# The last inverse level (level 32) of the mixer's A stage done in two head halves, and the output-weight splits interleaved with the first A tile on the scalar and vector engines

A Trainium2 kernel in raw Bass, reviewed for correctness before it was run.

## The reference

~~~python
import jax, jax.numpy as jnp
from jax import lax
import numpy as np
D_MODEL = 1024
BATCH = 1
SEQ = 2048
DEPTH = 1
CHUNK = 64
EPS = 1e-6
HG_WIDTH = D_MODEL // 2
HG_DK = 128
HG_DV = 128
HG_HEADS = HG_WIDTH // HG_DK
RW_WIDTH = D_MODEL - HG_WIDTH
RW_HEAD = 64
RW_HEADS = RW_WIDTH // RW_HEAD
RW_DECAY_LORA = 64
RW_A_LORA = 64
RW_GATE_LORA = 128
RW_GN_EPS = 64e-5
HG_COLS = 4 * HG_WIDTH
RW_COLS = 3 * RW_WIDTH + RW_DECAY_LORA + RW_A_LORA + RW_GATE_LORA
IN_COLS = HG_COLS + RW_COLS
D_FF = ((8 * D_MODEL // 3 + 255) // 256) * 256
kernel_name = 'hymba_hgrn2_rwkv7_hybrid_block'
def rmsnorm(x, w):
    xf = x.astype(jnp.float32)
    y = xf * lax.rsqrt(jnp.mean(xf * xf, axis=-1, keepdims=True) + EPS)
    return (y * w.astype(jnp.float32)).astype(x.dtype)
def token_shift(p):
    return jnp.pad(p[:, :-1], ((0, 0), (1, 0), (0, 0)))
def hgrn2_mixer(q, f_logit, i, g, lb, norm_w):
    B, T, _ = q.shape
    N = T // CHUNK
    f32 = jnp.float32
    qf = jax.nn.silu(q.astype(f32))
    fs = lb + (1.0 - lb) * jax.nn.sigmoid(f_logit.astype(f32))
    logf = jnp.log(fs)
    kf = 1.0 - fs
    vf = i.astype(f32)
    def blocks(z, d):
        return z.reshape(B, N, CHUNK, HG_HEADS, d).transpose(0, 3, 1, 2, 4)
    qb, kb, lb_ = blocks(qf, HG_DK), blocks(kf, HG_DK), blocks(logf, HG_DK)
    vb = blocks(vf, HG_DV)
    b = jnp.cumsum(lb_, axis=3)
    b_ref = b[:, :, :, CHUNK // 2:CHUNK // 2 + 1]
    b_last = b[:, :, :, -1:]
    scores = jnp.einsum('bhnik,bhnjk->bhnij', qb * jnp.exp(b - b_ref), kb * jnp.exp(b_ref - b))
    mask = jnp.tril(jnp.ones((CHUNK, CHUNK), dtype=bool))
    scores = jnp.where(mask, scores, 0.0)
    o = jnp.einsum('bhnij,bhnjv->bhniv', scores, vb)
    U = jnp.einsum('bhnck,bhncv->bhnkv', kb * jnp.exp(b_last - b), vb)
    chunk_decay = jnp.exp(b_last[:, :, :, 0])
    def step(S, inp):
        dec, u = inp
        return dec[..., None] * S + u, S
    S0 = jnp.zeros((B, HG_HEADS, HG_DK, HG_DV), f32)
    _, S_prev = lax.scan(step, S0, (jnp.moveaxis(chunk_decay, 2, 0), jnp.moveaxis(U, 2, 0)))
    S_prev = jnp.moveaxis(S_prev, 0, 2)
    o = o + jnp.einsum('bhnck,bhnkv->bhncv', qb * jnp.exp(b), S_prev)
    o = o * lax.rsqrt(jnp.mean(o * o, axis=-1, keepdims=True) + EPS)
    o = o.transpose(0, 2, 3, 1, 4).reshape(B, T, HG_WIDTH)
    o = o * norm_w.astype(f32) * jax.nn.silu(g.astype(f32))
    return o.astype(q.dtype)
def rwkv7_mixer(p, mix, w0, w2, a0, a2, g2, k_k, k_a, r_k, ln_w, ln_b):
    B, T, _ = p.shape
    f32 = jnp.float32
    dtype = p.dtype
    pf = p.astype(f32)
    pf = pf + (token_shift(pf) - pf) * mix.astype(f32)
    r, k, v, dw, da, dg = jnp.split(pf, [RW_WIDTH, 2 * RW_WIDTH, 3 * RW_WIDTH,
                                         3 * RW_WIDTH + RW_DECAY_LORA,
                                         3 * RW_WIDTH + RW_DECAY_LORA + RW_A_LORA], axis=-1)
    w = -jax.nn.softplus(-(w0.astype(f32) + jnp.tanh(dw) @ w2.astype(f32))) - 0.5
    decay = jnp.exp(-jnp.exp(w))
    a = jax.nn.sigmoid(a0.astype(f32) + da @ a2.astype(f32))
    g = jax.nn.sigmoid(dg) @ g2.astype(f32)
    def heads(z):
        return z.reshape(B, T, RW_HEADS, RW_HEAD)
    kk = heads(k * k_k.astype(f32))
    kk = kk / jnp.maximum(jnp.sqrt(jnp.sum(kk * kk, axis=-1, keepdims=True)), 1e-12)
    k = k * (1.0 + (a - 1.0) * k_a.astype(f32))
    rh, wh, kh, vh, ah = heads(r), heads(decay), heads(k), heads(v), heads(a)
    def step(S, inp):
        r_t, w_t, k_t, v_t, kk_t, a_t = inp
        sa = jnp.einsum('bhvk,bhk->bhv', S, -kk_t)
        S = S * w_t[:, :, None, :] + sa[..., None] * (kk_t * a_t)[:, :, None, :] \
            + v_t[..., None] * k_t[:, :, None, :]
        return S, jnp.einsum('bhvk,bhk->bhv', S, r_t)
    S0 = jnp.zeros((B, RW_HEADS, RW_HEAD, RW_HEAD), f32)
    xs = tuple(jnp.moveaxis(z, 1, 0) for z in (rh, wh, kh, vh, kk, ah))
    _, y = lax.scan(step, S0, xs)
    y = jnp.moveaxis(y, 0, 1)
    mu = jnp.mean(y, axis=-1, keepdims=True)
    var = jnp.mean(jnp.square(y - mu), axis=-1, keepdims=True)
    y = ((y - mu) * lax.rsqrt(var + RW_GN_EPS)).reshape(B, T, RW_WIDTH)
    y = y * ln_w.astype(f32) + ln_b.astype(f32)
    bonus = jnp.sum(rh * kh * r_k.astype(f32), axis=-1, keepdims=True) * vh
    y = (y + bonus.reshape(B, T, RW_WIDTH)) * g
    return y.astype(dtype)
def setup_inputs(seed: int = 0) -> dict:
    key = jax.random.key(seed)
    ks = jax.random.split(key, 24)
    f32 = jnp.float32
    nrm = lambda k, shape, s: jax.random.normal(k, shape, f32) * s
    return {
        'x': jax.random.normal(ks[0], (BATCH, SEQ, D_MODEL), f32),
        'norm1_w': 1.0 + nrm(ks[1], (DEPTH, D_MODEL), 0.05),
        'w_in': nrm(ks[2], (DEPTH, D_MODEL, IN_COLS), D_MODEL ** -0.5),
        'hg_lower_bounds': nrm(ks[3], (DEPTH + 1, HG_WIDTH), 0.1),
        'hg_norm_w': 1.0 + nrm(ks[4], (DEPTH, HG_WIDTH), 0.05),
        'rw_mix': jax.random.uniform(ks[5], (DEPTH, RW_COLS), f32),
        'rw_w0': jax.random.uniform(ks[6], (DEPTH, RW_WIDTH), f32, -5.0, -0.5),
        'rw_w2': nrm(ks[7], (DEPTH, RW_DECAY_LORA, RW_WIDTH), 0.1 * RW_DECAY_LORA ** -0.5),
        'rw_a0': nrm(ks[8], (DEPTH, RW_WIDTH), 0.5),
        'rw_a2': nrm(ks[9], (DEPTH, RW_A_LORA, RW_WIDTH), 0.5 * RW_A_LORA ** -0.5),
        'rw_g2': nrm(ks[10], (DEPTH, RW_GATE_LORA, RW_WIDTH), RW_GATE_LORA ** -0.5),
        'rw_k_k': 0.85 + nrm(ks[11], (DEPTH, RW_WIDTH), 0.05),
        'rw_k_a': 1.0 + nrm(ks[12], (DEPTH, RW_WIDTH), 0.05),
        'rw_r_k': nrm(ks[13], (DEPTH, RW_HEADS, RW_HEAD), 0.1),
        'rw_ln_w': 1.0 + nrm(ks[14], (DEPTH, RW_WIDTH), 0.05),
        'rw_ln_b': nrm(ks[15], (DEPTH, RW_WIDTH), 0.02),
        'w_out': nrm(ks[16], (DEPTH, D_MODEL, D_MODEL), D_MODEL ** -0.5),
        'norm2_w': 1.0 + nrm(ks[17], (DEPTH, D_MODEL), 0.05),
        'ffn_w1': nrm(ks[18], (DEPTH, D_MODEL, D_FF), D_MODEL ** -0.5),
        'ffn_w3': nrm(ks[19], (DEPTH, D_MODEL, D_FF), D_MODEL ** -0.5),
        'ffn_w2': nrm(ks[20], (DEPTH, D_FF, D_MODEL), D_FF ** -0.5),
        'final_norm_w': 1.0 + nrm(ks[21], (D_MODEL,), 0.05),
    }
def reference(x, norm1_w, w_in, hg_lower_bounds, hg_norm_w, rw_mix, rw_w0, rw_w2, rw_a0,
              rw_a2, rw_g2, rw_k_k, rw_k_a, rw_r_k, rw_ln_w, rw_ln_b, w_out, norm2_w,
              ffn_w1, ffn_w3, ffn_w2, final_norm_w):
    lbs = jnp.cumsum(jax.nn.softmax(hg_lower_bounds.astype(jnp.float32), axis=0), axis=0)
    for l in range(DEPTH):
        h = rmsnorm(x, norm1_w[l])
        proj = h @ w_in[l]
        q, f_logit, i, g = jnp.split(proj[..., :HG_COLS], 4, axis=-1)
        o_hg = hgrn2_mixer(q, f_logit, i, g, lbs[l], hg_norm_w[l])
        o_rw = rwkv7_mixer(proj[..., HG_COLS:], rw_mix[l], rw_w0[l], rw_w2[l], rw_a0[l], rw_a2[l],
                           rw_g2[l], rw_k_k[l], rw_k_a[l], rw_r_k[l], rw_ln_w[l], rw_ln_b[l])
        x = x + jnp.concatenate([o_hg, o_rw], axis=-1) @ w_out[l]
        h = rmsnorm(x, norm2_w[l])
        x = x + (jax.nn.silu(h @ ffn_w1[l]) * (h @ ffn_w3[l])) @ ffn_w2[l]
    return rmsnorm(x, final_norm_w)
_drawn_inputs = setup_inputs
def setup_inputs(seed=0):
    import zlib
    import numpy as np
    out = dict(_drawn_inputs(seed))
    spreads = {}
    factors = {'hg_lower_bounds': 8.0,
     'hg_norm_w': 2.844,
     'rw_w2': 8.0,
     'rw_k_k': 3.921,
     'rw_k_a': 2.761,
     'rw_ln_w': 3.086,
     'rw_ln_b': 7.759,
     'norm2_w': 2.686}
    for name, (base, spread) in spreads.items():
        noise = np.random.default_rng([zlib.crc32(name.encode()), seed]).standard_normal(out[name].shape)
        drawn = base * np.exp(spread * noise) if base else spread * noise
        out[name] = __import__('jax').numpy.asarray(drawn.astype(out[name].dtype))
    for name, factor in factors.items():
        out[name] = (out[name] * factor).astype(out[name].dtype)
    return out
~~~

## The kernel before

This version passed the check below.

Parts that the change does not touch are left out, as marked.

~~~python
from contextlib import ExitStack
import concourse.bass as bass
from concourse import mybir
F32 = mybir.dt.float32
F32R = mybir.dt.float32r
I32 = mybir.dt.int32
ALU = mybir.AluOpType
ACT = mybir.ActivationFunctionType
AX = mybir.AxisListType
P = 128
CHUNK = 64
BLOCK = 512
EPS = 1e-6
GN_EPS = 64e-5
SIGMOID_CAP = 1e18
KK_GUARD = 1e-24
LN_SCALE = 65536.0
HALF_LN_LN_SCALE = 0.5 * 16 * 0.6931471805599453
DECAY = 0.6065306597126334
ONE_SET = "natural_log_exp_and_others"
SILU_SET = "silu_and_others"
SQRT_SET = "sqrt_and_others"
# ... lines 23 to 43 left out
def make_masks(pool, consts, tri, made_by):
# ... lines 45 to 60 left out
    for i in range(6):
        L = 1 << i
# ... lines 63 to 78 left out
def project(nc, dims, consts, keep, A, S):
    D, T, W = dims["D"], dims["T"], dims["W"]
    KT = D // P
    HALVES = 2
    TH = T // HALVES
    NB = TH // BLOCK
    TILES = TH // P
    BT = BLOCK // P
    BC = BLOCK // CHUNK
    UNITS = W // P
    RW0 = 4 * W
    LORA0 = RW0 + 3 * W
    COL = dims["COL"]
    prm, ident, headsum = consts["prm"], consts["ident"], consts["headsum"]
    w_in = A["w_in"]
    with ExitStack() as ctx:
        def sb(name, shape, dt=F32):
            return ctx.enter_context(nc.sbuf_tensor("p_" + name, shape, dt))
        def sem(name):
            return ctx.enter_context(nc.semaphore("p_" + name))
# ... lines 99 to 117 left out
        bank = [ctx.enter_context(nc.psum_tensor(f"p_bank{i}", [P, BLOCK], F32)) for i in range(8)]
        K_, WD, AA, R_, SS, V_ = bank[0:6]
        F_, Q_, G_, I_ = bank[6], bank[7], bank[0], bank[1]
        DWDA, DG = bank[2], bank[3]
        TURN = [bank[4 + i][:, :].rearrange("p (a b) -> p a b", a=BT) for i in range(4)]
# ... lines 123 to 126 left out
        NPE = Stages(sem("norm_pe"), "turn0 turn1", ahead=2)
        NST = Stages(sem("norm_stat"), "square ln rstd", ahead=2)
        NSC = Stages(sem("norm_scale"), "scaled", ahead=2)
        NHI, NLO = Stages(sem("norm_hi"), "hi0 hi1", ahead=2), Stages(sem("norm_lo"), "lo0 lo1", ahead=2)
        WLA, WLD = Stages(sem("split_lora_hi"), "dwda dg"), Stages(sem("split_lora_lo"), "dwda dg")
        WRA, WRD = Stages(sem("split_rw_hi"), "k r v"), Stages(sem("split_rw_lo"), "k r v")
        WHA, WHD = Stages(sem("split_hg_hi"), "f q g i"), Stages(sem("split_hg_lo"), "f q g i")
        ULD = Stages(sem("rw_unit_cols"), "k_a omka", ahead=1)
        ULL = Stages(sem("rw_unit_lora"), "lora")
        LPE = Stages(sem("lora_pe"), "dwda dg", ahead=1)
        LACT = Stages(sem("lora_act"), "mixa expa copya mixg expg", ahead=1)
        LDVE = Stages(sem("lora_dve"), "pa a1 rec tanh pg g1 sdg", ahead=1)
        LPOOL = Stages(sem("lora_pool"), "ca sa cg sg", ahead=1)
        RPE = Stages(sem("rw_pe"), "k w a r ss v", ahead=1)
        RACT = Stages(sem("rw_act"), "mk ew ea sq lw sg la a mr pp qq px ee dd mv ln inv", ahead=1)
        RDVE = Stages(sem("rw_dve"), "k w1 a1 cs dm dx r rho mx v kappa rk kk alpha beta", ahead=1)
        RPOOL = Stages(sem("rw_pool"), "ck sk cr sr t kp cv sv ak", ahead=1)
        HPE = Stages(sem("hg_pe"), "f q g i", ahead=1)
        HACT = Stages(sem("hg_act"), "ef nf sf lf eq nq sq pp qq ee dd eg ng sg i", ahead=1)
        HDVE = Stages(sem("hg_dve"), "f1 kf cs dm q1 qs qt kt g1 gs", ahead=1)
        LSP, RSP, HSP = (Stages(sem(k + "_stored"), "s", ahead=1) for k in ("lora", "rw", "hg"))
# ... lines 148 to 560 left out
        def _(dve):
# ... lines 562 to 689 left out
            with dve.Fori(0, HALVES) as hf:
# ... lines 691 to 698 left out
                def lo(j, s):
                    n = hf * TILES + j * 2 + s
                    for i in range(2):
                        cols = (slice(None), slice(i * BT, (i + 1) * BT), bass.ds((j * 2 + s) * P, P))
                        dve.wait_ge(NHI.sem, NHI.at(n, f"hi{i}"))
                        split_lo(dve, hT[1][cols], TURN[2 * s + i], hT[0][cols]).then_inc(NLO.sem, NLO.one(f"lo{i}"))
                scale(0, 0)
                apart(dve, between["dve"])
# ... lines 707 to 752 left out
        def _(pool):
# ... lines 754 to 756 left out
            pool.wait_ge(loaded_c, 48)
            def carried(mm, c, own, n, before, after, full, name):
                pool.wait_ge(own.sem, own.at(n - 1, after))
                apart(pool, between["pool"])
                pool.tensor_copy(mm[:, 0:1], column(carry, c)).then_inc(own.sem, own.one(before))
                pool.wait_ge(full.sem, full.at(n, name))
                pool.wait_ge(own.sem, own.at(n, before))
                apart(pool, between["pool"])
                pool.tensor_copy(column(carry, c), mm[:, BLOCK:BLOCK + 1]).then_inc(own.sem, own.one(after))
            def rw_unit(hf, p):
                u = hf * UNITS + p
# ... lines 768 to 799 left out
def mix(nc, dims, consts, keep, A, S):
    D, T, W, COL = dims["D"], dims["T"], dims["W"], dims["COL"]
    KT = D // P
    NT = T // P
    NC = keep["NC"]
    H = W // 64
    U = W // P
    prm, ident, bd = consts["prm"], consts["ident"], consts["headsum"]
    lm, eye, mk, himask, headsel = (consts[k] for k in ("lm", "eye", "mk", "himask", "headsel"))
    LEVELS = (2, 4, 8, 16, 32)
    ZEROED = 8
    with ExitStack() as ctx:
        def sb(name, shape, dt=F32):
            return ctx.enter_context(nc.sbuf_tensor("m_" + name, shape, dt))
        def sem(name):
            return ctx.enter_context(nc.semaphore("m_" + name))
# ... lines 816 to 848 left out
        bank = [ctx.enter_context(nc.psum_tensor(f"m_bank{i}", [P, 512], F32)) for i in range(8)]
# ... lines 850 to 854 left out
        ldc, ldA, ldH, ldG, ldX = (sem("ld" + k) for k in "cAHGX")
        between = {k: sem("between_" + k) for k in ("sp", "pe", "dve")}
        ldW = [sem(f"ldW{k}") for k in range(KT)]
        stX, stH = sem("st_x"), sem("st_h")
        flat = [sc[1][:, c].rearrange("p h t -> p (h t)") for c in range(2)]
        flat += [hg_ch[:, 2 * i:2 * i + 2].rearrange("p u k t -> p (u k t)") for i in range(2)]
        stage = flat + [oh[:, :], hrow[:, :], xt[:, :], bk[1][:, :, :].rearrange("p c w -> p (c w)")]
        F3 = keep["L"][:, :].rearrange("p (u c) -> p u c", c=NC)
        setup = {k: sem("setup_" + k) for k in ("act", "dve")}
        APE = Stages(sem("a_pe"), "v bk0 bk1 bonus sc0 sc1 " + " ".join(f"y{l} z{l}" for l in LEVELS), ahead=2)
        AACT = Stages(sem("a_act"), "v0 v1 bk0 at00 at01 at10 at11 Y2 Y4 Y8 Y16 Y32a Y32b", ahead=2)
        ADVE = Stages(sem("a_dve"), "bk1 bon bv sc00 sc01 sc10 sc11 Pm Pi t P1a P1b T2 P2a P2b T4 P4a P4b T8 P8a P8b T16 pst pfin", ahead=2)
        APOOL = Stages(sem("a_pool"), "bv " + " ".join(f"b{l}a b{l}b" for l in LEVELS), ahead=2)
        BPE = Stages(sem("b_pe"), "r0 q0 u0 hk hs n0 y0 hi r1 q1 u1 n1 y1 hg ho hu0 o0 hu1 gate o1", ahead=2)
        BACT = Stages(sem("b_act"), "R0 U0 hk hi R1 U1 hg ysb sq rl re sqo ol oe", ahead=2)
        BDVE = Stages(sem("b_dve"), "hs a0 m0 a1 m1 sm ymu ha0 vs yn ha1 gy os on", ahead=2)
        BPOOL = Stages(sem("b_pool"), "F0 F1 hm0 yw yb hm1 og", ahead=2)
        CPE = Stages(sem("c_pe"), "ot1 ot0 op0 op1 ht0 ht1", ahead=3)
        CACT = Stages(sem("c_act"), "oh1 oh0 sx xl xe h0 h1", ahead=3)
        CDVE = Stages(sem("c_dve"), "ol1 ol0 x0 x1 h", ahead=3)
        CSP = Stages(sem("c_sp"), "s", ahead=3)
        credit = {"pe": [APE, BPE, CPE], "act": [AACT, BACT, CACT], "dve": [ADVE, BDVE, CDVE], "pool": [APOOL, BPOOL],
                  "sp": [CSP]}
        def begin(eng, who):
            for s in credit[who]:
                eng.sem_inc(s.sem, s.ahead * len(s.names))
        def tiles(eng, tile, after_first=None):
            tile(-1, 1, True, False, False)
            if after_first:
# ... lines 884 to 892 left out
        def _(sp):
# ... lines 894 to 909 left out
            for k in range(KT):
                sp.dma_start(stage[k], A["w_out"][k * P:(k + 1) * P, :]).then_inc(ldW[k], 16)
            def tile(n, par, ahead, now, behind):
                if isinstance(n, int) and n == 0:
                    sp.wait_ge(setup["dve"], ZEROED + KT)
                    load_hg(0)
                    load_gate(0)
                    load_x(0)
                if ahead and (not isinstance(n, int) or n + 2 < NT):
                    sp.wait_ge(APE.sem, APE.at(n + 1, "sc1"))
                    apart(sp, between["sp"])
                    sp.wait_ge(BPE.sem, BPE.at(n, "q1"))
# ... lines 922 to 961 left out
        def _(pe):
            begin(pe, "pe")
            def mm(out, lhs, rhs, start=True, stop=True):
                return pe.matmul(out, lhs, rhs, start=start, stop=stop, skip_group_check=True)
            def A_turn(n, s):
                pe.wait_ge(ldA, 48 * (n + 1))
                pe.wait_ge(ADVE.sem, ADVE.at(n - 1, "pfin"))
                for u in range(U):
                    last = pe.transpose(b4[2][:, u], vr_ch[:, u, 0], ident[:, :])
                last.then_inc(APE.sem, APE.one("v"))
                for c in range(2):
                    pe.wait_ge(CACT.sem, CACT.at(n - 3, f"h{c}"))
                    for u in range(U):
                        last = pe.transpose(b4[c][:, u], bk_ch[:, u, c], ident[:, :])
                    last.then_inc(APE.sem, APE.one(f"bk{c}"))
            def A_bonus(n):
                pe.wait_ge(AACT.sem, AACT.at(n, "bk0"))
                for u in range(U):
                    last = mm(bank[0][:, 2 * u:2 * u + 2], vr_ch[:, u, 1], headsel[:, :])
                last.then_inc(APE.sem, APE.one("bonus"))
            def A_scores(n, s, c):
                if c == 0:
                    pe.wait_ge(ADVE.sem, ADVE.at(n, "bon"))
                    pe.wait_ge(ADVE.sem, ADVE.at(n, "bk1"))
                else:
                    pe.wait_ge(ADVE.sem, ADVE.at(n, "sc00"))
                    pe.wait_ge(ADVE.sem, ADVE.at(n, "sc01"))
                    pe.wait_ge(AACT.sem, AACT.at(n, "at00"))
                    pe.wait_ge(AACT.sem, AACT.at(n, "at01"))
                t = slice(c * 64, c * 64 + 64)
                for u in range(U):
                    for par in range(2):
                        rows = slice(64 * par, 64 * par + 64)
                        last = mm(b4[par][:, u], bk_ch[rows, u, c], ar[s][rows, u, :, t])
                last.then_inc(APE.sem, APE.one(f"sc{c}"))
            def A_y(n, l):
                i = LEVELS.index(l)
                pe.wait_ge(APOOL.sem, APOOL.at(n, f"b{l}b"))
                pe.wait_ge(ADVE.sem, ADVE.at(n, "t" if i == 0 else f"T{LEVELS[i - 1]}"))
                if i == 0:
                    pe.wait_ge(AACT.sem, AACT.at(n, "v1"))
                for h in range(H):
                    last = mm(b8[2][:, h], bl[(i + 1) % 2][:, h], ts[:, h])
                last.then_inc(APE.sem, APE.one(f"y{l}"))
            def A_z(n, l):
                i = LEVELS.index(l)
                if l == 32:
                    pe.wait_ge(AACT.sem, AACT.at(n, "Y32b"))
                    pe.wait_ge(ADVE.sem, ADVE.at(n, "pst"))
                    for h in range(H):
                        last = mm(b8[2][:, h], yb[:, h], pst[:, h])
                else:
                    pe.wait_ge(AACT.sem, AACT.at(n, f"Y{l}"))
                    pe.wait_ge(ADVE.sem, ADVE.at(n, f"P{l // 2}b"))
                    for h in range(H):
                        last = mm(b8[2][:, h], pb[:, h], ys[:, h])
                last.then_inc(APE.sem, APE.one(f"z{l}"))
            def B_r(n, s, c):
                t = slice(c * 64, c * 64 + 64)
                if c == 0:
                    pe.wait_ge(AACT.sem, AACT.at(n, "v1"))
                    pe.wait_ge(ADVE.sem, ADVE.at(n, "sc11"))
                    pe.wait_ge(BDVE.sem, BDVE.at(n - 1, "gy"))
# ... lines 1025 to 1046 left out
            def B_n(n, s, c):
                t = slice(c * 64, c * 64 + 64)
                pe.wait_ge(BACT.sem, BACT.at(n, f"U{c}"))
                pe.wait_ge(ADVE.sem, ADVE.at(n, "bk1"))
                pe.wait_ge(AACT.sem, AACT.at(n, "bk0"))
                if c == 0:
                    pe.wait_ge(CDVE.sem, CDVE.at(n - 1, "ol1"))
# ... lines 1054 to 1064 left out
            def H_scores(n):
                pe.wait_ge(CDVE.sem, CDVE.at(n - 1, "ol0"))
                for u in range(U):
                    last = mm(b4[6][:, u], hg_ch[:, u, 1], hg_ch[:, u, 0])
                last.then_inc(BPE.sem, BPE.one("hs"))
            def H_turn(n, kind, b, name):
                for u in range(U):
                    last = pe.transpose(b4[b][:, u], hg_ch[:, u, kind], ident[:, :])
                last.then_inc(BPE.sem, BPE.one(name))
            def H_o(n):
                pe.wait_ge(BDVE.sem, BDVE.at(n, "hs"))
                pe.wait_ge(BACT.sem, BACT.at(n, "hi"))
                pe.wait_ge(BACT.sem, BACT.at(n, "hg"))
# ... lines 1078 to 1094 left out
            def C_turn(n, src, first, b, name):
                for a in range(4):
                    last = pe.transpose(b4[b][:, a], src[:, first + a * P:first + (a + 1) * P], ident[:, :])
                last.then_inc(CPE.sem, CPE.one(name))
            def C_out(n, i, ks):
                for k in ks:
                    last = three_passes(pe, bank[i][:, :], (spl[0][:, k], spl[1][:, k]),
                                        (wout[0][:, k, i * 512:(i + 1) * 512], wout[1][:, k, i * 512:(i + 1) * 512]),
                                        k == 0, k == KT - 1)
                if k == KT - 1:
                    last.then_inc(CPE.sem, CPE.one(f"op{i}"))
            def tile(n, par, ahead, now, behind):
                s, t = par, 1 - par
                if ahead:
# ... lines 1109 to 1128 left out
                if now:
                    H_scores(n)
                    B_n(n, s, 0)
                    B_y(n, s, 0)
                    pe.wait_ge(BDVE.sem, BDVE.at(n, "hs"))
                    H_turn(n, 2, 6, "hi")
                    B_r(n, s, 1)
                if behind:
                    if ahead:
                        pe.wait_ge(AACT.sem, AACT.at(n + 1, "at10"))
                        pe.wait_ge(ADVE.sem, ADVE.at(n + 1, "sc10"))
                    pe.wait_ge(CDVE.sem, CDVE.at(n - 1, "ol0"))
# ... lines 1141 to 1162 left out
                if behind:
                    if ahead:
                        pe.wait_ge(AACT.sem, AACT.at(n + 1, "at11"))
                        pe.wait_ge(ADVE.sem, ADVE.at(n + 1, "sc11"))
                    C_out(n - 1, 1, range(KT // 2))
# ... lines 1168 to 1177 left out
                if now:
                    H_u(n, 1)
                    pe.wait_ge(ldG, 16 * (n + 1))
                    pe.wait_ge(BACT.sem, BACT.at(n, "U1"))
                    mm(bank[3][:, :], sdg[:, :], g2[:, :]).then_inc(BPE.sem, BPE.one("gate"))
                if ahead:
                    A_z(n + 1, 16)
# ... lines 1185 to 1192 left out
                if behind:
                    pe.wait_ge(CDVE.sem, CDVE.at(n - 1, "h"))
                    C_turn(n - 1, hrow, 0, 0, "ht0")
                    C_turn(n - 1, hrow, 512, 1, "ht1")
            def after_first():
                pe.wait_ge(setup["dve"], KT + ZEROED)
                pe.wait_ge(ldc, 64)
            pe.wait_ge(setup["dve"], ZEROED)
            tiles(pe, tile, after_first)
        @block.scalar
        def _(act):
            begin(act, "act")
            act.preload_act_table_set(ONE_SET)
            act.wait_ge(setup["dve"], ZEROED)
            def after_first():
                for k in range(KT):
                    act.wait_ge(ldW[k], 16)
                    split_hi(act, wout[0][:, k], stage[k]).then_inc(setup["act"], 1)
            def copy(dst, src, s, name, scale=1.0):
                act.activation(dst, src, ACT.Copy, scale=scale).then_inc(s.sem, s.one(name))
            def rsqrt(dst, src, width, eps, names, n, s=BACT):
                act.activation(dst, src, ACT.Ln, scale=1.0 / width, bias=column(prm, COL[eps])).then_inc(s.sem, s.one(names[0]))
                act.wait_ge(s.sem, s.at(n, names[0]))
                act.activation(dst, dst, ACT.Exp, scale=-0.5).then_inc(s.sem, s.one(names[1]))
            def Y(n, l):
                act.wait_ge(APE.sem, APE.at(n, f"y{l}"))
                copy(ys[:, :, :], b8[2], AACT, f"Y{l}")
            def tile(n, par, ahead, now, behind):
                s, t = par, 1 - par
                m = n + 1
                if ahead:
                    act.wait_ge(APE.sem, APE.at(m, "v"))
                    act.wait_ge(BPE.sem, BPE.at(m - 2, "y1"))
                    for c in range(2):
                        copy(uv[t][64:128, c], bp[2][64 * c:64 * c + 64], AACT, f"v{c}")
                    act.wait_ge(APE.sem, APE.at(m, "bk0"))
                    copy(bk[t][:, 0], bank[0][:, :], AACT, "bk0")
                if now:
# ... lines 1231 to 1233 left out
                if ahead:
                    act.wait_ge(APOOL.sem, APOOL.at(m - 1, "b32b"))
                    for par_ in range(2):
                        act.wait_ge(ADVE.sem, ADVE.at(m, f"sc0{par_}"))
                        copy(at[0:64, par_ * U:(par_ + 1) * U], b4[par_][0:64, :, 0:64], AACT, f"at0{par_}")
                if behind:
                    act.wait_ge(CPE.sem, CPE.at(n - 1, "ot1"))
                    split_hi(act, spl[0][:, 4:8], b4[4]).then_inc(CACT.sem, CACT.one("oh1"))
                    act.wait_ge(CPE.sem, CPE.at(n - 1, "ot0"))
                    split_hi(act, spl[0][:, 0:4], b4[6]).then_inc(CACT.sem, CACT.one("oh0"))
                if now:
                    act.wait_ge(BPE.sem, BPE.at(n, "u0"))
                    copy(uv[s][0:64, 0], bp[3][0:64], BACT, "U0")
                if ahead:
                    for par_ in range(2):
                        act.wait_ge(ADVE.sem, ADVE.at(m, f"sc1{par_}"))
                        copy(at[64:128, par_ * U:(par_ + 1) * U], b4[par_][0:64, :, 0:64], AACT, f"at1{par_}")
                if now:
                    act.wait_ge(BPE.sem, BPE.at(n, "hk"))
                    act.wait_ge(BPE.sem, BPE.at(n - 1, "hu1"))
                    copy(ktok[:, :, :], b4[7], BACT, "hk")
                    act.wait_ge(BPE.sem, BPE.at(n, "hi"))
                    copy(itok[:, :, :], b4[6], BACT, "hi")
                    act.wait_ge(BPE.sem, BPE.at(n, "r1"))
                    copy(ry[64:128], bp[3][64:128], BACT, "R1", -1.0)
                    act.wait_ge(BPE.sem, BPE.at(n, "u1"))
                    copy(uv[s][0:64, 1], bp[3][0:64], BACT, "U1")
                if ahead:
                    Y(m, 2)
                if now:
                    act.wait_ge(BPE.sem, BPE.at(n, "hg"))
                    act.wait_ge(BPOOL.sem, BPOOL.at(n - 1, "og"))
                    copy(gtok[:, :, :], b4[7], BACT, "hg")
                    act.wait_ge(BPE.sem, BPE.at(n, "y1"))
                    copy(ry[:, :, :, :], bp[5], BACT, "ysb")
                if ahead:
                    Y(m, 4)
                if now:
                    act.wait_ge(BDVE.sem, BDVE.at(n, "ymu"))
                    act.wait_ge(BDVE.sem, BDVE.at(n - 1, "os"))
                    act.activation(sq[:, :].rearrange("p (a b c) -> p a b c", a=4, b=2), ry[:, :, :, :], ACT.Square)\
                       .then_inc(BACT.sem, BACT.one("sq"))
                if ahead:
                    Y(m, 8)
                if now:
                    act.wait_ge(BDVE.sem, BDVE.at(n, "vs"))
                    rsqrt(rstd, vstat, 64, "gneps", ("rl", "re"), n)
                if ahead:
                    Y(m, 16)
                if behind:
                    act.wait_ge(CDVE.sem, CDVE.at(n - 1, "x1"))
                    act.wait_ge(CSP.sem, CSP.at(n - 2, "s"))
                    act.activation(hrow[:, :], xt[:, :], ACT.Square, accum_out=xstat).then_inc(CACT.sem, CACT.one("sx"))
                if ahead:
                    act.wait_ge(APE.sem, APE.at(m, "y32"))
                    act.wait_ge(APE.sem, APE.at(m - 1, "z32"))
                    for c, k in ((0, "a"), (1, "b")):
                        r = slice(64 * c, 64 * c + 64)
                        copy(yb[r, :, r], b8[2][r], AACT, "Y32" + k)
                if behind:
                    act.wait_ge(CACT.sem, CACT.at(n - 1, "sx"))
                    act.wait_ge(CDVE.sem, CDVE.at(n - 2, "h"))
                    rsqrt(xrstd, xstat, D, "eps", ("xl", "xe"), n - 1, CACT)
                if now:
                    act.wait_ge(BPE.sem, BPE.at(n, "o1"))
                    act.activation(sq[:, :], bank[7][:, :], ACT.Square).then_inc(BACT.sem, BACT.one("sqo"))
                    act.wait_ge(BDVE.sem, BDVE.at(n, "os"))
                    act.wait_ge(BDVE.sem, BDVE.at(n - 1, "on"))
                    rsqrt(orstd, ostat, P, "eps", ("ol", "oe"), n)
                if behind:
                    act.wait_ge(CPE.sem, CPE.at(n - 1, "ht1"))
                    copy(hrow[:, 0:512], bank[0][:, :], CACT, "h0")
                    copy(hrow[:, 512:1024], bank[1][:, :], CACT, "h1")
            tiles(act, tile, after_first)
        @block.vector
        def _(dve):
            begin(dve, "dve")
            for z in (nst, hst, hsc, pb, bl[0], bl[1], yb):
                dve.memset(z[:, :, :], 0.0).then_inc(setup["dve"], 1)
            E3 = keep["E"][:, :].rearrange("p (u c) -> p u c", c=NC)
            dve.tensor_tensor(F3[:, :, 0:NC - 1], F3[:, :, 0:NC - 1], E3[:, :, 1:NC], ALU.mult).then_inc(setup["dve"], 1)
            dve.wait_ge(setup["dve"], ZEROED)
            def after_first():
                for k in range(KT):
                    dve.wait_ge(setup["act"], k + 1)
                    split_lo(dve, wout[1][:, k], stage[k], wout[0][:, k]).then_inc(setup["dve"], 1)
                dve.wait_ge(setup["dve"], KT + ZEROED)
                dve.wait_ge(ldc, 64)
            def tt(dst, a, b, op, s, name):
                dve.tensor_tensor(dst, a, b, op).then_inc(s.sem, s.one(name))
            def scores(n, t, c):
                dve.wait_ge(APE.sem, APE.at(n, f"sc{c}"))
                dve.wait_ge(BPE.sem, BPE.at(n - 2, "y1"))
                for par in range(2):
                    tt(sc[t][:, c, par * U:(par + 1) * U], b4[par],
                       mk[:, :, :].rearrange("p a b -> p (a b)").unsqueeze(1).broadcast_to([P, U, P]), ALU.mult,
                       ADVE, f"sc{c}{par}")
            def T_(n, l):
                dve.wait_ge(APE.sem, APE.at(n, f"z{l}"))
                tt(ts[:, :, :], ts[:, :, :], b8[2], ALU.subtract, ADVE, f"T{l}")
                dve.wait_ge(ADVE.sem, ADVE.at(n, f"T{l}"))
# ... lines 1335 to 1355 left out
            def C_lo(n, i, b, name):
                dve.wait_ge(CACT.sem, CACT.at(n, name[0] + "h" + name[2]))
                split_lo(dve, spl[1][:, 4 * i:4 * i + 4], b4[b], spl[0][:, 4 * i:4 * i + 4]).then_inc(CDVE.sem, CDVE.one(name))
            def add_x(n, i):
                dve.wait_ge(ldX, 16 * (n + 1))
                dve.wait_ge(CPE.sem, CPE.at(n, f"op{i}"))
                tt(xt[:, i * 512:(i + 1) * 512], xt[:, i * 512:(i + 1) * 512], bank[i][:, :], ALU.add, CDVE, f"x{i}")
            def tile(n, par, ahead, now, behind):
                s, t = par, 1 - par
                m = n + 1
                if ahead:
                    dve.wait_ge(APE.sem, APE.at(m, "bk1"))
                    dve.wait_ge(BPE.sem, BPE.at(m - 2, "n1"))
                    dve.tensor_copy(bk[t][:, 1], bank[1][:, :]).then_inc(ADVE.sem, ADVE.one("bk1"))
                    dve.wait_ge(APE.sem, APE.at(m, "bonus"))
                    dve.tensor_copy(bon[:, :], bank[0][:, 0:H]).then_inc(ADVE.sem, ADVE.one("bon"))
                    dve.wait_ge(ADVE.sem, ADVE.at(m, "bon"))
                    dve.wait_ge(AACT.sem, AACT.at(m, "v1"))
                    dve.wait_ge(BPOOL.sem, BPOOL.at(m - 2, "yb"))
                    tt(bv[t][:, :, :, :].rearrange("p a b c -> p (a b) c"), b8[2],
                       bon[:, :].unsqueeze(2).broadcast_to([P, H, 64]), ALU.mult, ADVE, "bv")
# ... lines 1377 to 1382 left out
                if now:
                    dve.wait_ge(BPE.sem, BPE.at(n, "hs"))
                    dve.wait_ge(BPE.sem, BPE.at(n - 1, "ho"))
                    apart(dve, between["dve"])
                    dve.copy_predicated(hsc[:, :, :], himask[:, :].unsqueeze(1).broadcast_to([P, U, P]), b4[6])\
                       .then_inc(BDVE.sem, BDVE.one("hs"))
                if ahead:
                    dve.wait_ge(AACT.sem, AACT.at(m, "at11"))
                    dve.wait_ge(ADVE.sem, ADVE.at(m - 1, "pfin"))
                    tt(pst[:, :, :], at[:, :, :], lm[:, 0].unsqueeze(1).broadcast_to([P, H, 64]), ALU.mult, ADVE, "Pm")
                    dve.wait_ge(ADVE.sem, ADVE.at(m, "Pm"))
                    tt(pst[:, :, :], pst[:, :, :], eye[:, :].unsqueeze(1).broadcast_to([P, H, 64]), ALU.add, ADVE, "Pi")
                    dve.wait_ge(ADVE.sem, ADVE.at(m, "Pi"))
                    dve.wait_ge(APE.sem, APE.at(m - 1, "y32"))
                    dve.transpose(ts[:, :, :], pst[:, :, :]).then_inc(ADVE.sem, ADVE.one("t"))
                if now:
                    state(n, 0)
                if ahead:
                    dve.wait_ge(APE.sem, APE.at(m - 1, "z16"))
                    for c, k in ((0, "a"), (1, "b")):
                        r = slice(64 * c, 64 * c + 64)
                        dve.tensor_copy(pb[r, :, r], pst[r]).then_inc(ADVE.sem, ADVE.one("P1" + k))
                if behind:
                    add_x(n - 1, 0)
                if now:
                    state(n, 1)
                if ahead:
                    T_(m, 2)
                    P_(m, 2)
                if now:
                    dve.wait_ge(BACT.sem, BACT.at(n, "ysb"))
                    total(ystat, ry8, "sm")
                    dve.wait_ge(BDVE.sem, BDVE.at(n, "sm"))
                    dve.scalar_tensor_tensor(out=ry8, in0=ystat.unsqueeze(2).broadcast_to([P, H, 64]), scalar=-1.0 / 64,
                                             in1=ry8, op0=ALU.mult, op1=ALU.add).then_inc(BDVE.sem, BDVE.one("ymu"))
                if ahead:
                    T_(m, 4)
                    P_(m, 4)
                if now:
                    add_h(n, 0)
                    dve.wait_ge(BACT.sem, BACT.at(n, "sq"))
                    total(vstat, sq8, "vs")
                if ahead:
                    T_(m, 8)
                    P_(m, 8)
                if now:
                    dve.wait_ge(BACT.sem, BACT.at(n, "re"))
                    tt(ry8, ry8, rstd.unsqueeze(2).broadcast_to([P, H, 64]), ALU.mult, BDVE, "yn")
                if ahead:
                    T_(m, 16)
                    dve.transpose(pst[:, :, :], ts[:, :, :]).then_inc(ADVE.sem, ADVE.one("pst"))
                if behind:
                    add_x(n - 1, 1)
                if now:
                    add_h(n, 1)
                if behind:
                    dve.wait_ge(CACT.sem, CACT.at(n - 1, "xe"))
                    dve.scalar_tensor_tensor(out=hrow[:, :], in0=xt[:, :], scalar=xrstd, in1=n2row[:, :], op0=ALU.mult,
                                             op1=ALU.mult).then_inc(CDVE.sem, CDVE.one("h"))
                if ahead:
                    dve.wait_ge(APE.sem, APE.at(m, "z32"))
                    dve.wait_ge(ADVE.sem, ADVE.at(m, "pst"))
                    dve.wait_ge(BPE.sem, BPE.at(m - 2, "u1"))
                    tt(pf[t][:, :, :], pst[:, :, :], b8[2], ALU.subtract, ADVE, "pfin")
                if now:
                    dve.wait_ge(BPOOL.sem, BPOOL.at(n, "yb"))
                    dve.wait_ge(BPE.sem, BPE.at(n, "gate"))
                    dve.wait_ge(CPE.sem, CPE.at(n - 1, "ot1"))
# ... lines 1451 to 1459 left out
        def _(pool):
            begin(pool, "pool")
            pool.wait_ge(setup["dve"], ZEROED)
            pool.wait_ge(ldc, 64)
            def tt(dst, a, b, op, s, name):
# ... lines 1465 to 1477 left out
            def hm(n, c):
                pool.wait_ge(BDVE.sem, BDVE.at(n, f"ha{c}"))
                tt(hst[:, :, :], hst[:, :, :], factor(n, c)[:, U:2 * U].broadcast_to([P, U, P]), ALU.mult, BPOOL, f"hm{c}")
            def tile(n, par, ahead, now, behind):
                s, t = par, 1 - par
                m = n + 1
# ... lines 1484 to 1486 left out
                if ahead:
                    pool.wait_ge(ADVE.sem, ADVE.at(m, "bv"))
                    tt(bv[t][:, :, :, :].rearrange("p a b c -> p (a b c)"), bv[t][:, :, :, :].rearrange("p a b c -> p (a b c)"),
                       lnb[:, :], ALU.add, APOOL, "bv")
                    pool.wait_ge(AACT.sem, AACT.at(m, "at11"))
                    pool.wait_ge(APE.sem, APE.at(m - 1, "y32"))
                    pool.wait_ge(APOOL.sem, APOOL.at(m, "bv"))
                    level(m, 1)
# ... lines 1495 to 1498 left out
                if ahead:
                    pool.wait_ge(APE.sem, APE.at(m - 1, "y16"))
                    pool.wait_ge(BPOOL.sem, BPOOL.at(n, "F1"))
                    level(m, 2)
                    pool.wait_ge(APOOL.sem, APOOL.at(m, "b4b"))
                    pool.wait_ge(APE.sem, APE.at(m, "y2"))
                    level(m, 3)
                    pool.wait_ge(APOOL.sem, APOOL.at(m, "b8b"))
                    pool.wait_ge(APE.sem, APE.at(m, "y4"))
                    level(m, 4)
                    pool.wait_ge(APOOL.sem, APOOL.at(m, "b16b"))
                if now:
                    hm(n, 0)
                if ahead:
                    pool.wait_ge(APE.sem, APE.at(m, "y8"))
                    pool.wait_ge(BPOOL.sem, BPOOL.at(n, "hm0"))
                    level(m, 5)
# ... lines 1516 to 1529 left out
def feed(nc, dims, A, S, out):
    D, T, DF = dims["D"], dims["T"], dims["F"]
    KT = D // P
    HALVES = 2
    TH = T // HALVES
    NB = TH // BLOCK
    TILES = TH // P
    GROUPS = DF // (2 * P)
    DH = D // BLOCK
    ROUNDS = TILES * DH
    with ExitStack() as ctx:
        def sb(name, shape, dt=F32):
            return ctx.enter_context(nc.sbuf_tensor("f_" + name, shape, dt))
        def sem(name):
            return ctx.enter_context(nc.semaphore("f_" + name))
# ... lines 1545 to 1553 left out
        bank = [ctx.enter_context(nc.psum_tensor(f"f_bank{i}", [P, BLOCK], F32)) for i in range(8)]
# ... lines 1555 to 1558 left out
        WACT, WDVE = Stages(sem("split_hi"), "w0 w1 w2"), Stages(sem("split_lo"), "w0 w1 w2")
        UPE = Stages(sem("up_pe"), " ".join(f"a{j}{b} b{j}{b}" for j in range(2) for b in range(NB)), ahead=1)
        UACT = Stages(sem("up_act"), " ".join(f"s{j}{b} h{j}{b}" for j in range(2) for b in range(NB)), ahead=1)
        UDVE = Stages(sem("up_dve"), " ".join(f"m{j}{b} l{j}{b}" for j in range(2) for b in range(NB)), ahead=1)
        DPE = Stages(sem("down_pe"), " ".join(f"d{i}" for i in range(ROUNDS)), ahead=1)
        DDVE = Stages(sem("down_dve"), " ".join(f"d{i}" for i in range(ROUNDS)), ahead=1)
        SACT, SDVE = (Stages(sem("h_" + k), " ".join(f"h{b}{i}" for b in range(NB) for i in range(KT // 2))) for k in ("hi", "lo"))
        NACT = Stages(sem("norm_act"), " ".join(f"q{i}" for i in range(TILES)) + " root", ahead=1)
        NDVE = Stages(sem("norm_dve"), "ms rstd " + " ".join(f"y{i}" for i in range(TILES)), ahead=1)
# ... lines 1568 to 1571 left out
        def halves(eng, group, first=None, last=None):
            def half(hf, more):
                if first:
                    first(hf)
# ... lines 1576 to 1627 left out
        def _(pe):
            begin(pe, "pe")
            def up(G, j, hf):
                pe.wait_ge(WACT.sem, WACT.at(G, f"w{j}"))
                pe.wait_ge(WDVE.sem, WDVE.at(G, f"w{j}"))
                for b in range(NB):
# ... lines 1634 to 1636 left out
                    for x, name in ((0, "a"), (1, "b")):
                        s, stage = (UACT, "s") if x == 0 else (UDVE, "m")
                        if j == 0:
                            pe.wait_ge(s.sem, s.at(G - 1, f"{stage}1{b}"))
                        else:
                            pe.wait_ge(s.sem, s.at(G, f"{stage}0{b}"))
# ... lines 1643 to 1673 left out
        def _(act):
# ... lines 1675 to 1706 left out
            def last(hf):
                G = hf * GROUPS + GROUPS - 1
# ... lines 1709 to 1787 left out
def prepare(nc, dims, consts, A):
    W, COL = dims["W"], dims["COL"]
    U = W // P
    prm = consts["prm"]
    with ExitStack() as ctx:
        loaded = ctx.enter_context(nc.semaphore("c_loaded"))
        made_act = ctx.enter_context(nc.semaphore("c_act"))
        made_dve = ctx.enter_context(nc.semaphore("c_dve"))
        made_pool = ctx.enter_context(nc.semaphore("c_pool"))
        made_eps = ctx.enter_context(nc.semaphore("c_eps"))
# ... lines 1798 to 1854 left out
def hymba(nc, A, out):
    _, T, D = A["x"].shape
    W = D // 2
    U = W // P
# ... lines 1859 to 1864 left out
    NT, NC = T // P, T // CHUNK
    dims = {"D": D, "T": T, "W": W, "COL": COL, "F": A["ffn_w1"].shape[2]}
    A = dict(A)
# ... lines 1868 to 1870 left out
    S = {
        "rw": nc.dram_tensor("s_rw", (NT, P, U * 6, P), F32).ap(),
        "hg": nc.dram_tensor("s_hg", (NT, P, U * 4, P), F32).ap(),
        "sdg": nc.dram_tensor("s_sdg", (NT, P, P), F32).ap(),
        "x2": nc.dram_tensor("s_x2", (T, D), F32).ap(),
        "h2": nc.dram_tensor("s_h2", (D // P, P, T), F32).ap(),
    }
    with ExitStack() as ctx:
        def sb(name, shape, dt=F32):
            return ctx.enter_context(nc.sbuf_tensor(name, shape, dt))
# ... lines 1881 to 1888 left out
_INS = ["x", "norm1_w", "w_in", "hg_lower_bounds", "hg_norm_w", "rw_mix", "rw_w0", "rw_w2", "rw_a0", "rw_a2", "rw_g2",
        "rw_k_k", "rw_k_a", "rw_r_k", "rw_ln_w", "rw_ln_b", "w_out", "norm2_w", "ffn_w1", "ffn_w3", "ffn_w2", "final_norm_w"]
_OUTS = [((1, 2048, 1024), "float32")]
def kernel(**inputs):
# ... lines 1893 to 1898 left out
    for name in _INS:
        a = _np.ascontiguousarray(inputs[name])
        arrays[f"in_{name}_dram"] = a
        args.append(nc.dram_tensor(f"in_{name}_dram", a.shape, _mybir.dt.from_np(a.dtype), kind="ExternalInput").ap())
    for i, (shape, dtype) in enumerate(_OUTS):
        dt = _mybir.dt.from_np(_np.dtype(dtype))
        args.append(nc.dram_tensor(f"out_{i}_dram", shape, dt, kind="ExternalOutput").ap())
# ... lines 1906 to 1910 left out
~~~

## The change

The last doubling level of the triangular inverse was a serial chain: eight matmuls, two ScalarE copies into `yb`, then eight more matmuls. The change cuts it into two groups of four heads, so that ScalarE copies the first half while TensorE computes the second, and TensorE starts the final product on the first half while ScalarE copies the second. The splitting of `w_out` into high and low parts moves from after tile -1 into the waiting gaps of tile -1, two row blocks per level. Stage names on `a_pe` and `a_act` grow to match.

~~~diff
--- before.py
+++ after.py
@@ -860,10 +860,10 @@
         flat += [hg_ch[:, 2 * i:2 * i + 2].rearrange("p u k t -> p (u k t)") for i in range(2)]
         stage = flat + [oh[:, :], hrow[:, :], xt[:, :], bk[1][:, :, :].rearrange("p c w -> p (c w)")]
         F3 = keep["L"][:, :].rearrange("p (u c) -> p u c", c=NC)
         setup = {k: sem("setup_" + k) for k in ("act", "dve")}
-        APE = Stages(sem("a_pe"), "v bk0 bk1 bonus sc0 sc1 " + " ".join(f"y{l} z{l}" for l in LEVELS), ahead=2)
-        AACT = Stages(sem("a_act"), "v0 v1 bk0 at00 at01 at10 at11 Y2 Y4 Y8 Y16 Y32a Y32b", ahead=2)
+        APE = Stages(sem("a_pe"), "v bk0 bk1 bonus sc0 sc1 " + " ".join(f"y{l} z{l}" for l in LEVELS[:-1]) + " y32_0 y32 z32", ahead=2)
+        AACT = Stages(sem("a_act"), "v0 v1 bk0 at00 at01 at10 at11 Y2 Y4 Y8 Y16 Y32a0 Y32b0 Y32a1 Y32b1", ahead=2)
         ADVE = Stages(sem("a_dve"), "bk1 bon bv sc00 sc01 sc10 sc11 Pm Pi t P1a P1b T2 P2a P2b T4 P4a P4b T8 P8a P8b T16 pst pfin", ahead=2)
         APOOL = Stages(sem("a_pool"), "bv " + " ".join(f"b{l}a b{l}b" for l in LEVELS), ahead=2)
         BPE = Stages(sem("b_pe"), "r0 q0 u0 hk hs n0 y0 hi r1 q1 u1 n1 y1 hg ho hu0 o0 hu1 gate o1", ahead=2)
         BACT = Stages(sem("b_act"), "R0 U0 hk hi R1 U1 hg ysb sq rl re sqo ol oe", ahead=2)
@@ -1001,16 +1001,19 @@
                 if i == 0:
                     pe.wait_ge(AACT.sem, AACT.at(n, "v1"))
                 for h in range(H):
                     last = mm(b8[2][:, h], bl[(i + 1) % 2][:, h], ts[:, h])
+                    if l == 32 and h == H // 2 - 1:
+                        last.then_inc(APE.sem, APE.one("y32_0"))
                 last.then_inc(APE.sem, APE.one(f"y{l}"))
             def A_z(n, l):
                 i = LEVELS.index(l)
                 if l == 32:
-                    pe.wait_ge(AACT.sem, AACT.at(n, "Y32b"))
                     pe.wait_ge(ADVE.sem, ADVE.at(n, "pst"))
-                    for h in range(H):
-                        last = mm(b8[2][:, h], yb[:, h], pst[:, h])
+                    for half in range(2):
+                        pe.wait_ge(AACT.sem, AACT.at(n, f"Y32b{half}"))
+                        for h in range(half * H // 2, (half + 1) * H // 2):
+                            last = mm(b8[2][:, h], yb[:, h], pst[:, h])
                 else:
                     pe.wait_ge(AACT.sem, AACT.at(n, f"Y{l}"))
                     pe.wait_ge(ADVE.sem, ADVE.at(n, f"P{l // 2}b"))
                     for h in range(H):
@@ -1203,12 +1206,13 @@
         def _(act):
             begin(act, "act")
             act.preload_act_table_set(ONE_SET)
             act.wait_ge(setup["dve"], ZEROED)
-            def after_first():
-                for k in range(KT):
-                    act.wait_ge(ldW[k], 16)
-                    split_hi(act, wout[0][:, k], stage[k]).then_inc(setup["act"], 1)
+            def split_w(n, ks):
+                if isinstance(n, int) and n == -1:
+                    for k in ks:
+                        act.wait_ge(ldW[k], 16)
+                        split_hi(act, wout[0][:, k], stage[k]).then_inc(setup["act"], 1)
             def copy(dst, src, s, name, scale=1.0):
                 act.activation(dst, src, ACT.Copy, scale=scale).then_inc(s.sem, s.one(name))
             def rsqrt(dst, src, width, eps, names, n, s=BACT):
                 act.activation(dst, src, ACT.Ln, scale=1.0 / width, bias=column(prm, COL[eps])).then_inc(s.sem, s.one(names[0]))
@@ -1259,38 +1263,42 @@
                     act.wait_ge(BPE.sem, BPE.at(n, "u1"))
                     copy(uv[s][0:64, 1], bp[3][0:64], BACT, "U1")
                 if ahead:
                     Y(m, 2)
+                    split_w(n, range(0, 2))
                 if now:
                     act.wait_ge(BPE.sem, BPE.at(n, "hg"))
                     act.wait_ge(BPOOL.sem, BPOOL.at(n - 1, "og"))
                     copy(gtok[:, :, :], b4[7], BACT, "hg")
                     act.wait_ge(BPE.sem, BPE.at(n, "y1"))
                     copy(ry[:, :, :, :], bp[5], BACT, "ysb")
                 if ahead:
                     Y(m, 4)
+                    split_w(n, range(2, 4))
                 if now:
                     act.wait_ge(BDVE.sem, BDVE.at(n, "ymu"))
                     act.wait_ge(BDVE.sem, BDVE.at(n - 1, "os"))
                     act.activation(sq[:, :].rearrange("p (a b c) -> p a b c", a=4, b=2), ry[:, :, :, :], ACT.Square)\
                        .then_inc(BACT.sem, BACT.one("sq"))
                 if ahead:
                     Y(m, 8)
+                    split_w(n, range(4, 6))
                 if now:
                     act.wait_ge(BDVE.sem, BDVE.at(n, "vs"))
                     rsqrt(rstd, vstat, 64, "gneps", ("rl", "re"), n)
                 if ahead:
                     Y(m, 16)
+                    split_w(n, range(6, KT))
                 if behind:
                     act.wait_ge(CDVE.sem, CDVE.at(n - 1, "x1"))
                     act.wait_ge(CSP.sem, CSP.at(n - 2, "s"))
                     act.activation(hrow[:, :], xt[:, :], ACT.Square, accum_out=xstat).then_inc(CACT.sem, CACT.one("sx"))
                 if ahead:
-                    act.wait_ge(APE.sem, APE.at(m, "y32"))
-                    act.wait_ge(APE.sem, APE.at(m - 1, "z32"))
-                    for c, k in ((0, "a"), (1, "b")):
-                        r = slice(64 * c, 64 * c + 64)
-                        copy(yb[r, :, r], b8[2][r], AACT, "Y32" + k)
+                    for half, hs, done in ((0, slice(0, H // 2), "y32_0"), (1, slice(H // 2, H), "y32")):
+                        act.wait_ge(APE.sem, APE.at(m, done))
+                        for c, k in ((0, "a"), (1, "b")):
+                            r = slice(64 * c, 64 * c + 64)
+                            copy(yb[r, hs, r], b8[2][r, hs], AACT, f"Y32{k}{half}")
                 if behind:
                     act.wait_ge(CACT.sem, CACT.at(n - 1, "sx"))
                     act.wait_ge(CDVE.sem, CDVE.at(n - 2, "h"))
                     rsqrt(xrstd, xstat, D, "eps", ("xl", "xe"), n - 1, CACT)
@@ -1303,21 +1311,23 @@
                 if behind:
                     act.wait_ge(CPE.sem, CPE.at(n - 1, "ht1"))
                     copy(hrow[:, 0:512], bank[0][:, :], CACT, "h0")
                     copy(hrow[:, 512:1024], bank[1][:, :], CACT, "h1")
-            tiles(act, tile, after_first)
+            tiles(act, tile)
         @block.vector
         def _(dve):
             begin(dve, "dve")
             for z in (nst, hst, hsc, pb, bl[0], bl[1], yb):
                 dve.memset(z[:, :, :], 0.0).then_inc(setup["dve"], 1)
             E3 = keep["E"][:, :].rearrange("p (u c) -> p u c", c=NC)
             dve.tensor_tensor(F3[:, :, 0:NC - 1], F3[:, :, 0:NC - 1], E3[:, :, 1:NC], ALU.mult).then_inc(setup["dve"], 1)
             dve.wait_ge(setup["dve"], ZEROED)
+            def split_w(n, ks):
+                if isinstance(n, int) and n == -1:
+                    for k in ks:
+                        dve.wait_ge(setup["act"], k + 1)
+                        split_lo(dve, wout[1][:, k], stage[k], wout[0][:, k]).then_inc(setup["dve"], 1)
             def after_first():
-                for k in range(KT):
-                    dve.wait_ge(setup["act"], k + 1)
-                    split_lo(dve, wout[1][:, k], stage[k], wout[0][:, k]).then_inc(setup["dve"], 1)
                 dve.wait_ge(setup["dve"], KT + ZEROED)
                 dve.wait_ge(ldc, 64)
             def tt(dst, a, b, op, s, name):
                 dve.tensor_tensor(dst, a, b, op).then_inc(s.sem, s.one(name))
@@ -1408,8 +1418,9 @@
                     state(n, 1)
                 if ahead:
                     T_(m, 2)
                     P_(m, 2)
+                    split_w(n, range(0, 2))
                 if now:
                     dve.wait_ge(BACT.sem, BACT.at(n, "ysb"))
                     total(ystat, ry8, "sm")
                     dve.wait_ge(BDVE.sem, BDVE.at(n, "sm"))
@@ -1417,21 +1428,24 @@
                                              in1=ry8, op0=ALU.mult, op1=ALU.add).then_inc(BDVE.sem, BDVE.one("ymu"))
                 if ahead:
                     T_(m, 4)
                     P_(m, 4)
+                    split_w(n, range(2, 4))
                 if now:
                     add_h(n, 0)
                     dve.wait_ge(BACT.sem, BACT.at(n, "sq"))
                     total(vstat, sq8, "vs")
                 if ahead:
                     T_(m, 8)
                     P_(m, 8)
+                    split_w(n, range(4, 6))
                 if now:
                     dve.wait_ge(BACT.sem, BACT.at(n, "re"))
                     tt(ry8, ry8, rstd.unsqueeze(2).broadcast_to([P, H, 64]), ALU.mult, BDVE, "yn")
                 if ahead:
                     T_(m, 16)
                     dve.transpose(pst[:, :, :], ts[:, :, :]).then_inc(ADVE.sem, ADVE.one("pst"))
+                    split_w(n, range(6, KT))
                 if behind:
                     add_x(n - 1, 1)
                 if now:
                     add_h(n, 1)
~~~

## The check

The check is the build for the chip, then a run in the instruction-level simulator with its race detector on. The run must end, and the outputs must be finite and agree with the reference within bounds. The ways it can end:

A. it passes
B. a data race: two accesses to the same memory (SBUF, PSUM or DRAM) that nothing orders, a PSUM bank conflict among them
C. a semaphore race: a wait that different increments can meet, or an increment or clear that is not ordered with a wait and can change what the wait sees
D. deadlock or hang: instructions wait on each other for ever, whether the build finds the cycle, the simulator stops, or the run times out
E. NaN or inf turns up in an output or on the way
F. wrong values: finite, but they differ from the reference by more than the check allows
G. a read of memory that was never written or still holds another tile's data, or an access out of bounds
H. the build refuses the kernel: no space, an operand or instruction that the hardware rules do not allow, or a check of the builder such as low-precision accumulation
I. the chip stops the program with an error

## The review, before the run

**PSUM bank 2 during level 32 (highest risk).** `b8[2]` holds eight heads of 64 fp32 columns. That is 512 fp32, exactly the 2 KiB of one bank. Its definition is left out, but `bank[i]` is `[P, 512]` and `b4[2]`, `bp[2]` and `b8[2]` are used as views of the same bank.

Before the change, ScalarE waited for `y32`, after all eight matmuls, and TensorE waited for `Y32b`, after both copies. The bank changed owner as a whole.

Now `last.then_inc(APE.sem, APE.one("y32_0"))` fires at `h == 3`. ScalarE then runs `copy(yb[r, hs, r], b8[2][r, hs])` on heads 0-3. TensorE goes straight on to `mm(b8[2][:, h], ...)` for heads 4-7, with no wait between.

The columns are disjoint (0-255 against 256-511). However, the bank is the same, and the matmuls write all 128 partitions, so they share quadrants with ScalarE's reads of partitions 0-63 and 64-127. Nothing orders these pairs.

The same happens one step later. After `Y32b0`, `A_z` writes heads 0-3 of bank 2 while ScalarE may still be reading heads 4-7 for `Y32a1` and `Y32b1`.

The Trainium skill's PSUM page says a TensorE write and a ScalarE read of one bank and quadrant collide even at disjoint columns; semaphores must guard the bank, not the address.

The old code keeps that rule even for two readers. DVE waits for `AACT.at(m, "v1")` before `bv` reads `b8[2]`, although it needs no data from that copy. ScalarE likewise waits for `sc0{par_}` before reading `b4[par_]`. Visible work elsewhere overlaps across banks: `bk0` in bank 0 is copied while `bk1` goes to bank 1. The new halves are the first visible split inside a bank, and they recur for every A tile.

**Byte-level dependences at level 32.** These are sound. `Y32b0` comes after both row halves of heads 0-3, so `A_z` has its `yb` data and overwrites only columns already read. `pfin` still waits for `z32`. All matmuls use `start=True` with no accumulation across heads, so cleared written-bits lose nothing.

**Removed wait on `APE.at(m - 1, "z32")`.** It was redundant. `y32_0` of tile m is a later count on the same semaphore, and matmuls finish in order, so the previous reads of `yb` are done.

**Counts.** `a_pe` has 6 + 8 + 3 = 17 names and 17 increments per tile. `y32_0` is on h=3 and `y32` on h=7, so no matmul carries two. `a_act` has 15 names, and the copies issue a0, b0, a1, b1 in list order. `begin` scales with `len(s.names)`. The visible uses of `y32`, `y16` and `z32` still resolve, and no visible line uses the old `Y32b`.

**Weight splits.** `split_w` acts only for the Python int n = -1, and ranges 0-2, 2-4, 4-6 and 6-8 cover KT = 8. `setup["act"]` still reaches 8 and `setup["dve"]` 8 + 8.

**Staging buffers.** In tile -1, t = 0, so `sc[0]` and `bk[0]` are in use while the staging takes `sc[1]` and `bk[1]`. ScalarE's first write to `bk[1]` waits for `v` of tile 1. TensorE issues that only after its `after_first` wait of `KT + ZEROED`. SP reloads `hg_ch` and `xt` after the same count.

**Deadlock.** ScalarE runs Y2, splits 0-1, Y4, and so on. DVE runs T2, P2, the low splits 0-1, T4, and so on. Each low split needs only the matching high split, which needs a DMA already issued. `y4` needs T2, which precedes the DVE wait. There is no cycle.

**Shapes and numerics.** `yb[r, hs, r]` and `b8[2][r, hs]` are both [64, 4, 64], and the arithmetic is unchanged. `yb` is zeroed before use.

The least trust goes to the two-half loop in ScalarE's level-32 copy, together with the matching `A_y` and `A_z`.

A 0.13, B 0.77, C 0.02, D 0.02, E 0.01, F 0.01, G 0.01, H 0.02, I 0.01

Forecast: B

## The result

The version failed with a data race.

~~~text
PsumBankConflict: PSUM bank conflict (core 0): Activation READ(m_bank2) and the earlier PE WRITE(m_bank2) both use PSUM bank 2, partitions 0-31, and nothing orders them: the earlier instruction is PE instruction #3160 and engine Activation is only synchronized with PE instructions through #3156. Two engines may not access one 2048-byte PSUM bank within the same 32-partition quadrant at the same time, reads included and whether or not their bytes overlap (here partitions 0-127 on PE and 0-63 on Activation): the bank is one single-ported RAM per partition and the hardware does not arbitrate. On trn2 the NEFF runs to completion and NRT reports TRAINIUM_NC_ERROR_TYPE_PSUM_COLLISION (NRT_EXEC_COMPLETED_WITH_ERR, code 1004), a colliding read can return corrupted data and a colliding Activation or DVE write is mostly dropped; measured for every pairing of a PE write, an Activation read or write and a DVE read or write in one block, clean across quadrants and across banks. Order the two with a semaphore wait, or put them on different banks. (neuron-cc's scheduler fences such pairs, in a pass concourse does not run; Tile serializes the accesses to each PSUM bank.)
Prior Instruction I-5690 :  PE Matmult out=[dt.float32@m_bank2_set+448:[[512, 128], [1, 64]]] in=[dt.float32@m_ts_set+448:[[512, 128], [1, 64]], dt.float32@m_bl1_set+896:[[1024, 128], [1, 128]]] start_tensor_calc=True stop_tensor_calc=True tile_size=(128, 128) tile_position=(0, 0)  update:S[m_a_pe]++1
Current Instruction I-7331 : ACT Activation wait:S[m_a_pe]>=49 out=[dt.float32@m_yb_set:[[1024, 64], [128, 4], [1, 64]]] in=[dt.float32@m_bank2_set:[[512, 64], [1, 256]], 0, 1, 0] func=ActivationFunctionType.Copy  update:S[m_a_act]++1
~~~

## The repair

A later version passed the same check. Against the failing version:

~~~diff
--- before.py
+++ after.py
@@ -994,20 +994,23 @@
                         rows = slice(64 * par, 64 * par + 64)
                         last = mm(b4[par][:, u], bk_ch[rows, u, c], ar[s][rows, u, :, t])
                 last.then_inc(APE.sem, APE.one(f"sc{c}"))
             def A_y(n, l):
                 i = LEVELS.index(l)
                 pe.wait_ge(APOOL.sem, APOOL.at(n, f"b{l}b"))
                 pe.wait_ge(ADVE.sem, ADVE.at(n, "t" if i == 0 else f"T{LEVELS[i - 1]}"))
                 if i == 0:
                     pe.wait_ge(AACT.sem, AACT.at(n, "v1"))
+                if l == 32:
+                    pe.wait_ge(BACT.sem, BACT.at(n - 1, "ysb"))
                 for h in range(H):
-                    last = mm(b8[2][:, h], bl[(i + 1) % 2][:, h], ts[:, h])
+                    b = 5 if l == 32 and h >= H // 2 else 2
+                    last = mm(b8[b][:, h], bl[(i + 1) % 2][:, h], ts[:, h])
                     if l == 32 and h == H // 2 - 1:
                         last.then_inc(APE.sem, APE.one("y32_0"))
                 last.then_inc(APE.sem, APE.one(f"y{l}"))
             def A_z(n, l):
                 i = LEVELS.index(l)
                 if l == 32:
                     pe.wait_ge(ADVE.sem, ADVE.at(n, "pst"))
                     for half in range(2):
                         pe.wait_ge(AACT.sem, AACT.at(n, f"Y32b{half}"))
@@ -1291,19 +1294,19 @@
                 if behind:
                     act.wait_ge(CDVE.sem, CDVE.at(n - 1, "x1"))
                     act.wait_ge(CSP.sem, CSP.at(n - 2, "s"))
                     act.activation(hrow[:, :], xt[:, :], ACT.Square, accum_out=xstat).then_inc(CACT.sem, CACT.one("sx"))
                 if ahead:
                     for half, hs, done in ((0, slice(0, H // 2), "y32_0"), (1, slice(H // 2, H), "y32")):
                         act.wait_ge(APE.sem, APE.at(m, done))
                         for c, k in ((0, "a"), (1, "b")):
                             r = slice(64 * c, 64 * c + 64)
-                            copy(yb[r, hs, r], b8[2][r, hs], AACT, f"Y32{k}{half}")
+                            copy(yb[r, hs, r], b8[(2, 5)[half]][r, hs], AACT, f"Y32{k}{half}")
                 if behind:
                     act.wait_ge(CACT.sem, CACT.at(n - 1, "sx"))
                     act.wait_ge(CDVE.sem, CDVE.at(n - 2, "h"))
                     rsqrt(xrstd, xstat, D, "eps", ("xl", "xe"), n - 1, CACT)
                 if now:
                     act.wait_ge(BPE.sem, BPE.at(n, "o1"))
                     act.activation(sq[:, :], bank[7][:, :], ACT.Square).then_inc(BACT.sem, BACT.one("sqo"))
                     act.wait_ge(BDVE.sem, BDVE.at(n, "os"))
                     act.wait_ge(BDVE.sem, BDVE.at(n - 1, "on"))
~~~

## Which parts matter

Each of these was run through the same check:

- only the part of the repair at lines 1003 to 1004 (from `for h in range(H):`) of the failing version: failed with a data race, as before
- only the part of the repair at lines 1300 to 1300 (from `copy(yb[r, hs, r], b8[2][r, hs], AACT, f"Y32{k}{half}")`) of the failing version: failed with a data race, as before

## Why

**The pair in the message.** The level-32 product of `A_y` puts eight heads of 64 fp32 columns into `b8[2]`, one full 2 KiB bank. The PE write named by the tool is at `m_bank2_set+448`, with `m_ts_set+448` and `m_bl1_set+896` as inputs. 448 / 64 = 7 and 896 / 128 = 7, so it is head 7. `bl[(i + 1) % 2]` with i = 4 is `bl[1]`, as it also is for levels 2 and 8. The write comes four PE instructions after the `y32_0` increment (below), so the level is 32.

The Activation read covers 64 partitions and 256 columns of bank 2. It writes the first four heads of `yb` on partitions 0-63, so it is the copy `Y32a0`.

**The missing order.** Activation waits for `S[m_a_pe]>=49`. `begin` adds 2 x 17 = 34, and `y32_0` is the 15th name, so 34 + 15 = 49 is `y32_0` of A tile 0, issued from `tile(-1, 1, True, False, False)`.

That increment sits on head 3, four matmuls before head 7. This agrees with "only synchronized with PE instructions through #3156" against a write at #3160. After head 3, PE goes on to heads 4-7 in the same bank with no wait. Each of those writes covers partitions 0-127, and the copy reads partitions 0-63. The columns are disjoint, but the bank and the quadrants are shared, which is what the checker forbids.

**A second pair.** After `Y32b0`, `A_z` writes heads 0-3 of bank 2. Activation then has only the `y32` wait before its copies of heads 4-7 from the same bank. Nothing orders those two either. The message names only the first pair.

**The repair.** `b = 5 if l == 32 and h >= H // 2 else 2` sends heads 4-7 of the level-32 product to bank 5, and `b8[(2, 5)[half]]` makes the second copy read them there. While Activation reads bank 2, PE writes bank 5. While Activation reads bank 5, `A_z` writes bank 2, whose last Activation read is `Y32b0`, already waited for. Both pairs are gone and the overlap stays. This is a cure, not a silencing: the accesses no longer share a bank.

The part runs show that neither edit passes alone.

- **`A_y` part alone (lines 1003 to 1004).** It still failed with a data race. Bank 2 no longer receives heads 4-7 of the level-32 product of `A_y`, but the second-half copies still read bank 2 against `A_z`, which is the second pair. Those copies would also read the wrong data.
- **Copy part alone (line 1300).** It still failed with a data race. PE still writes heads 4-7 to bank 2 with nothing ordering those writes against the reads of `Y32a0` and `Y32b0`.

No message is printed for either part run, so the pairs given for them come from the code.

**The added wait.** `pe.wait_ge(BACT.sem, BACT.at(n - 1, "ysb"))` guards the new use of bank 5, which ScalarE reads in `copy(ry[:, :, :, :], bp[5], BACT, "ysb")`. Visible code appears to order this already: `y32` waits for `T16`, which waits for `z16`, which waits for `Y16`, and ScalarE issues `Y16` after `ysb` of the same trip. The repair without this wait was not run.

In the other direction, PE's wait for `Y32b1` before the second half of `A_z` puts the copies out of bank 5 before PE's later writes there.

**What has no part in it.** The repair leaves the `split_w` interleaving, the longer name lists and the dropped wait on `APE.at(m - 1, "z32")` as they were, and that version passed.

**Not settled.** No run shows whether waiting for full `y32` before any copy, and for both second-half copies before `A_z` starts, would also pass. That would give up the overlap.

## On a chip

Yes, it can do harm: the Trainium skill's PSUM page measures a TensorE write against a ScalarE read in one bank and quadrant, disjoint columns included, as raising `PSUM_COLLISION` (status 1004) and mostly giving the reader wrong data. The page describes a collision as two engines in the bank at the same time, with wrong reads near the edge of that window even without the error, and nothing shown measures how often these short matmuls and copies would overlap.

## The review in hindsight

The review named the fault, the letter and the place. The deciding step was to look past the columns: "The columns are disjoint (0-255 against 256-511). However, the bank is the same", followed by the check that the matmuls' 128 partitions share quadrants with the copies.

It also found the second pair, `A_z` on heads 0-3 against the copies of heads 4-7. The message does not mention that pair, but the part run that changed only `A_y` and still raced fits it.

Its count of 17 names on `a_pe` is borne out by the tool's wait value, 34 + 15 = 49.

One supporting sentence is looser than the code. "The new halves are the first visible split inside a bank" overlooks bank 3, where `bp[3][64:128]` and `bp[3][0:64]` are read as separate halves under separate waits. Those halves lie in different quadrants, so the conclusion does not change, but the sentence should have said "within one quadrant".

## What to carry to other kernels

When a wait on a whole PSUM tile is split into waits on column halves so that producer and consumer overlap, check bank and 32-partition quadrant, not columns alone: disjoint columns of one bank and quadrant can still collide. Check both directions, the producer's remaining writes against the first early read and the next product's writes against the later reads. Putting the second half in another bank keeps the overlap, but writer and reader must both move, and the new bank's earlier and later users must be ordered too.
